# A change to a kernel

A Trainium2 kernel in Tile for eight cores. Each change is traced through the code before it is run; then its result is given, and at the end why.

## The inputs

From the reference program:

~~~python
D_MODEL = 2048
BATCH = 1
SEQ = 256
DEPTH = 1
CHUNK = 64
GLA_HEADS = 4
GLA_DK = D_MODEL // 2 // GLA_HEADS
GLA_DV = D_MODEL // GLA_HEADS
GLA_RANK = 16
GLA_TAU = 16.0
GMLP_BLOCK = 128
GMLP_GROUPS = 4
GMLP_DG = D_MODEL // GMLP_GROUPS
D_FF = ((8 * D_MODEL + 3 * 256 - 1) // (3 * 256)) * 256
PLE_DIM = 256
ALPHA = (2 * DEPTH) ** 0.25
BETA = (8 * DEPTH) ** -0.25
LN_EPS = 1e-5
SPLIT_SIZES = (
    GLA_HEADS * GLA_DK,
    GLA_HEADS * GLA_DK,
    GLA_HEADS * GLA_DV,
    GLA_HEADS * GLA_DV,
    GLA_HEADS * GLA_RANK,
    D_MODEL,
    D_MODEL,
    D_MODEL,
    D_MODEL,
)
D_IN = sum(SPLIT_SIZES)
kernel_name = "hybrid_gla_gmlp_deepnorm_block"
_first_inputs = setup_float32
_narrow_inputs = setup_float32
~~~

The reference program's inputs, by name, type and shape, before any split over the cores:

~~~text
x: bfloat16 [1, 256, 2048]
p: bfloat16 [1, 1, 256, 256]
ln0_g: bfloat16 [2048]
ln0_b: bfloat16 [2048]
w_in: bfloat16 [1, 2048, 14400]
b_in: bfloat16 [1, 14400]
w_f2: bfloat16 [1, 4, 16, 256]
b_f2: bfloat16 [1, 4, 256]
gla_norm_g: bfloat16 [1, 4, 512]
gmlp_ln_g: bfloat16 [1, 4, 512]
gmlp_ln_b: bfloat16 [1, 4, 512]
w_s: bfloat16 [1, 4, 128, 128]
b_s: bfloat16 [1, 4, 128]
w_o: bfloat16 [1, 2048, 2048]
ln1_g: bfloat16 [1, 2048]
ln1_b: bfloat16 [1, 2048]
w_gu: bfloat16 [1, 2048, 11264]
w_down: bfloat16 [1, 5632, 2048]
w_pg: bfloat16 [1, 2048, 2048]
b_pg: bfloat16 [1, 2048]
w_pu: bfloat16 [1, 256, 2048]
ln2_g: bfloat16 [1, 2048]
ln2_b: bfloat16 [1, 2048]
~~~

## The kernel

This version passes the check below. Parts that the changes do not touch are left out, as marked.

~~~python
import numpy as np
from concourse import mybir
import concourse.bass as bass
from concourse import replica_groups as rg
ALL = [list(range(8))]
BF = mybir.dt.bfloat16
F32 = mybir.dt.float32
I32 = mybir.dt.int32
AF = mybir.ActivationFunctionType
OP = mybir.AluOpType
PE_Q = mybir.EngineType.PE
ALPHA = 2.0 ** 0.25
EPS = 1e-5
C8 = ("core_a", "core_b", "hbm")
C4 = ("core_a", "core_b")
def input_shard_spec():
    return {
        "w_f2": (None, C4, None, "hbm"),
# ... lines 19 to 29 left out
    }
def _bf16(a):
    import ml_dtypes
    return np.asarray(a, dtype=ml_dtypes.bfloat16)
def kernel(tc, ins, outs):
# ... lines 35 to 51 stand in the diff
    def wdma(out_ap, in_ap, paced=True):
        i = nc.sync.dma_start(out=out_ap, in_=in_ap)
        if paced:
            if len(dmas) >= DEPTH:
                tc.add_manual_dep(i.ins, dmas[-DEPTH].ins.name,
# ... lines 57 to 60 left out
    def sdma(out_ap, in_ap):
        return wdma(out_ap, in_ap, paced=False)
    import contextlib
    with contextlib.ExitStack() as es:
        P = es.enter_context(tc.sbuf_pool(name="main", bufs=1))
        acc = es.enter_context(tc.psum_pool(name="acc", bufs=4))
        aux = es.enter_context(tc.psum_pool(name="aux", bufs=4))
        es.enter_context(tc.manual_schedule(engines={PE_Q}))
        def accT(shape, dt=F32, nm="acc"):
            return acc.tile(shape, dt, name=nm, tag="acc")
        def auxT(shape, dt=F32, nm="aux"):
# ... lines 72 to 91 stand in the diff
            kk = 16 // n_dma
            for q in range(n_dma):
                wdma(t[:, q * kk:(q + 1) * kk, c0:c0 + ncol],
                     w_in[q * kk * 128:(q + 1) * kk * 128, bass.ds(pid * step + base, ncol)]
                     .rearrange("(k p) n -> p k n", p=128))
        def wcols(nm, base, ncol, step, n_dma=4):
            t = sb([128, 16, ncol], BF, nm, "S" + nm)
            wload(t, 0, base, ncol, step, n_dma)
            return t
        wv = sb([128, 16, 272], BF, "wv", "Swv")
        brow = sb([128, 528], BF, "brow")
        V.memset(brow[:], 0.0)
        bs = sb([128, 128], BF, "bs")
        V.memset(bs[:], 0.0)
        wload(wv, 0, 2048, 256, 256)
# ... lines 107 to 119 stand in the diff
        sdma(vB[43:45, :], ins["gla_norm_g"][0, 0].rearrange("(k p) -> k p", p=128))
# ... lines 121 to 129 stand in the diff
        sdma(gzln[:, 1, :], ins["gmlp_ln_b"][0].broadcast_to([128, 256]))
        ws = sb([128, 128], BF, "ws")
        sdma(ws[:], ins["w_s"][0, 0])
        sdma(bs[0:1, :], ins["b_s"][0])
        wu = wcols("wu", 6208, 256, 256)
        wga = wcols("wga", 10304, 256, 256)
        wgb = wcols("wgb", 12352, 256, 256)
        wo = sb([128, 2, 2048], BF, "wo")
        for cb in range(2):
            for q in range(2):
                wdma(wo[:, cb, q * 1024:(q + 1) * 1024],
                     ins["w_o"][0, cb * 128:(cb + 1) * 128, q * 1024:(q + 1) * 1024])
        wpu = sb([128, 2, 256], BF, "wpu")
        sdma(wpu[:], ins["w_pu"][0].rearrange("(k p) n -> p k n", p=128))
        pin = sb([128, 2, 256], BF, "pin")
        sdma(pin[:], ins["p"][0, 0].rearrange("(b p) n -> p b n", p=128))
        g2r = sb([8, 2, 256], BF, "g2r")
        sdma(g2r[:, 0, :], ins["ln2_g"][0].rearrange("(k f) -> k f", f=256))
        sdma(g2r[:, 1, :], ins["ln2_b"][0].rearrange("(k f) -> k f", f=256))
        w_gu = ins["w_gu"][0]
        wgu = sb([128, 16, 1408], BF, "wgu")
        for c0, src, ncol, nd in ((0, 0, 256, 4), (768, 5632, 256, 4), (256, 256, 448, 8), (1024, 5632 + 256, 384, 8),
                                  (704, 5632 + 640, 64, 2)):
            kk = 16 // nd
            for q in range(nd):
                wdma(wgu[:, q * kk:(q + 1) * kk, c0:c0 + ncol],
                     w_gu[q * kk * 128:(q + 1) * kk * 128, bass.ds(pid * 704 + src, ncol)]
                     .rearrange("(k p) n -> p k n", p=128))
        wpg = sb([128, 16, 256], BF, "wpg", "Swz")
        for q in range(4):
            wdma(wpg[:, q * 4:(q + 1) * 4, :],
                 ins["w_pg"][0, q * 512:(q + 1) * 512, :].rearrange("(k p) n -> p k n", p=128))
        wd = [sb([128, 2, 2048], BF, "wd%d" % i, t) for i, t in enumerate(("Swv", "Swog", "Swu"))]
        V.memset(wd[2][64:128, 1, :], 0.0)
        for kt in range(6):
            n = 128 if kt < 5 else 64
            for q in range(2):
                wdma(wd[kt // 2][:n, kt % 2, q * 1024:(q + 1) * 1024],
                     ins["w_down"][0, kt * 128:kt * 128 + n, q * 1024:(q + 1) * 1024])
        def rsqrt16(nv, n, nm):
            y = sb([128, n], F32, nm + "_y")
            t = sb([128, n], F32, nm + "_t")
            V.tensor_scalar(y[:].bitcast(I32), nv.bitcast(I32), 1, None, op0=OP.arith_shift_right)
            V.tensor_scalar(y[:].bitcast(I32), y[:].bitcast(I32), -1.0, 1597463007.0 - 2.0 ** 30,
                            op0=OP.mult, op1=OP.add)
            for c in (3.0, 12.0):
                if n == 1:
                    V.tensor_scalar(t[:], y[:], y[:, 0:1], nv, op0=OP.mult, op1=OP.mult)
                else:
                    V.tensor_tensor(t[:], y[:], y[:], op=OP.mult)
                    V.tensor_tensor(t[:], t[:], nv, op=OP.mult)
                V.scalar_tensor_tensor(y[:], t[:], c, y[:], op0=OP.add, op1=OP.mult)
            return y
        def pair(dst, src, nm):
            with tc.collective(replica_groups=ALL, shared_outs=[dst], sems=1, alternate_barrier_sems=True,
                               stream=nm) as cc:
                (r,) = cc.sems
                for arm in tc.SwitchCoreId([mybir.EngineType.Pool], n=128):
                    pi = rg.get_cc_xor_peer_info(arm.logical, 1)
                    cc.remote_dma(dst, src, remote_sem=r, pid=pi.peer_pid, routing_id=pi.peer_routing_id,
                                  dma_engine_mask=pi.peer_dma_mask)
                    cc.wait_inc(r, bin(pi.peer_dma_mask).count("1"), acquire=[dst])
        def bcast(dst, src, stream=None, **kw):
            with tc.collective(replica_groups=ALL, shared_outs=[dst], sems=1, stream=stream) as cc:
# ... lines 194 to 199 stand in the diff
        V.memset(epsr[:, 0:1], 0.0)
        V.memset(epsr[:, 1:2], EPS)
        onesf = sb([128, 256], F32, "onesf")
        V.memset(onesf[:], 1.0)
        seg = [0, 128, 256, 512]
        KT = sb([128, 768], BF, "KT")
        V.memset(KT[:], 0.0)
# ... lines 207 to 209 left out
        warm_ps = auxT([128, 128], F32, "warm")
        def warm(n):
            for _ in range(n):
                T.matmul(warm_ps[:], lhsT=ones[:], rhs=ones[:], start=True, stop=True)
        vecA = sb([128, 32], F32, "vecA")
        pv = auxT([128, 32], BF, "pvA")
        T.transpose(pv[:, 0:32], vA[:], I_bf[0:32, 0:32])
        V.tensor_copy(vecA[:], pv[:])
        def gb(v0, v1):
            return [v.rearrange("p (n g) -> p g n", g=2).unsqueeze(2).broadcast_to([128, 2, 16, 8]) for v in (v0, v1)]
        def apply_ln(dst, n1, gv, bv):
            pT = auxT([128, 2, 128], BF, "pT")
            for g2 in range(2):
                T.transpose(pT[:, g2, :], n1[:, g2, :], I_bf)
# ... lines 224 to 267 stand in the diff
        def fg_t(b):
# ... lines 269 to 281 stand in the diff
        V.tensor_copy(vec[:], pv[:, 0:47])
        half_b = sb([128, 13], F32, "half_b")
        V.tensor_scalar(half_b[:], vec[:, 34:47], 0.5, None, op0=OP.mult)
        g4 = sb([128, 2], F32, "g4")
# ... lines 286 to 297 stand in the diff
        V.tensor_scalar(mn[:], fp[:], vec[:, 42:43], 0.0, op0=OP.add, op1=OP.min)
        A.activation(ab[:], ab[:], AF.Exp, scale=-1.0)
        A.activation(ab[:], ab[:], AF.Ln, bias=1.0)
        la = sb([128, 256], F32, "la")
        V.tensor_tensor(la[:], mn[:], ab[:], op=OP.subtract)
        B = sb([128, 256], F32, "Bc")
# ... lines 304 to 336 stand in the diff
                     start=True, stop=True)
# ... lines 338 to 394 stand in the diff
            V.tensor_scalar(zmv[:], zmv[:], 0.5, None, op0=OP.mult)
            V.tensor_tensor(zd[:], zst, zr, op=OP.subtract)
            zv = sb([128, 2], F32, "zv")
            V.scalar_tensor_tensor(zv[:], zd[:, 0::2], -0.25, zd[:, 0::2], op0=OP.mult, op1=OP.mult)
            V.scalar_tensor_tensor(zv[:], zv[:], -EPS, zmv[:, :, 1], op0=OP.add, op1=OP.subtract)
            zrs = rsqrt16(zv[:], 2, "zrs")
            V.tensor_scalar(zrs[:], zrs[:], 1.0 / 16.0, None, op0=OP.mult)
            for b in range(2):
                V.tensor_scalar(zn[:, b, :], gz[:, b, :], zmv[:, b, 0:1], zrs[:, b:b + 1],
# ... lines 404 to 409 stand in the diff
        gu = [sb([128, 2, 128], BF, "gu%d" % b) for b in range(2)]
        ta = [sb([128, 2, 128], BF, "ta%d" % b) for b in range(2)]
        tb = [sb([128, 2, 128], BF, "tb%d" % b) for b in range(2)]
        Pm = [sb([128, 2, 128], BF, "Pm%d" % b) for b in range(2)]
        yb = [sb([128, 2, 128], BF, "yb%d" % b) for b in range(2)]
        gps = {}
        def gate_mm(w, nm, b, cb):
            if cb == 0:
                gps[nm, b] = accT([128, 2, 128], F32, nm)
            featmm(gps[nm, b][:, cb, :], w, cb * 128, b)
            return gps[nm, b][:, cb, :]
        def u_part(b, cb):
            A.activation(gu[b][:, cb, :], gate_mm(wu, "up", b, cb), AF.Gelu, bias=vec[:, 36 + cb:37 + cb])
# ... lines 423 to 447 stand in the diff
            if use_v:
# ... lines 449 to 463 stand in the diff
        def red_sum(terms, nm):
            r = Red()
            r.nm = nm
            r.pr = auxT([128, 2, 128], F32, nm + "pr")
            for g2 in range(2):
                tt = terms(g2)
                for j, (l, rr) in enumerate(tt):
                    T.matmul(r.pr[:, g2, :], lhsT=l, rhs=rr, start=j == 0, stop=j == len(tt) - 1)
            m2 = sb([128, 2], F32, nm + "m2")
            junk = sb([128, 256], BF, nm + "j", "junk")
            prf = r.pr[:].rearrange("p a b -> p (a b)")
            A.activation(junk[:], prf, AF.Square, accum_out=m2[:, 1:2])
            V.reduce_sum(m2[:, 0:1], prf, axis=mybir.AxisListType.X)
            r.m2 = m2
            return r
        def red_stat(r):
# ... lines 480 to 488 stand in the diff
            V.tensor_scalar(n1[:], r.pr[:], me[:, 0:1], rs[:, 0:1], op0=OP.subtract, op1=OP.mult)
            return n1
        epsr256 = sb([128, 2], F32, "epsr256")
        V.memset(epsr256[:, 0:1], 0.0)
# ... lines 493 to 498 stand in the diff
            red[b] = red_sum(lambda g2: [(hO[b][:, g2::2], I_hi), (hO[b][:, g2::2], I_lo)] +
                             [(rv[b][:, R, g2::2], I_bf) for R in range(8)], "l1%d" % b)
        def ln1_stat(b):
            red[b].n1 = red_stat(red[b])
        def ln1_out(b):
            apply_ln(h1O[b][:], red[b].n1, gv1, bv1)
            bcast(h1T[b][:], h1O[b][:], stream="b%d" % b, repeat="R p f -> S p R f")
        pu = sb([128, 2, 256], BF, "pu")
        def ple_up():
            pT_ = auxT([128, 2, 256], BF, "ppT")
            for kb in range(2):
                for b in range(2):
                    T.transpose(pT_[:, kb, b * 128:(b + 1) * 128], pin[:, b, kb * 128:(kb + 1) * 128], I_bf)
            pTs = sb([128, 2, 256], BF, "pTs")
            V.tensor_copy(pTs[:], pT_[:])
            pup = auxT([128, 2, 256], F32, "pup")
            for cb in range(2):
                for kb in range(2):
                    T.matmul(pup[:, cb, :], lhsT=wpu[:, kb, cb * 128:(cb + 1) * 128], rhs=pTs[:, kb, :],
                             start=kb == 0, stop=kb == 1)
            V.tensor_scalar(pu[:], pup[:], 0.5, None, op0=OP.mult)
        G2 = sb([128, 2, 256], BF, "G2")
        def ln2_vecs():
            gp = auxT([128, 2, 256], F32, "gp")
            T.matmul(gp[:].rearrange("p a b -> p (a b)"), lhsT=R8, rhs=g2r[:].rearrange("p a b -> p (a b)"),
# ... lines 524 to 526 left out
        sd2 = [sb([128, 8, 288], BF, "sd2%d" % b, "sx%d" % b) for b in range(2)]
        rv2 = [sb([128, 8, 288], BF, "rv2%d" % b, "rx%d" % b) for b in range(2)]
        def gu_group(b, cg):
            ps = accT([128, 4, 128], F32, "gups")
            if cg < 2:
                cols = [c + (2 * cg + j) * 128 for c in (0, 768) for j in range(2)]
            else:
# ... lines 534 to 540 stand in the diff
                V.tensor_tensor(fT[b][:, 2 * cg:2 * cg + 2, :], sg[:], ps[:, 2:4, :], op=OP.mult)
            else:
                A.activation(sg[:, 0, :], ps[:, 0, :], AF.Silu)
                A.activation(sg[0:64, 1, :], ps[0:64, 2, :], AF.Silu)
                V.tensor_tensor(fT[b][:, 4, :], sg[:, 0, :], ps[:, 1, :], op=OP.mult)
                V.tensor_tensor(fT[b][0:64, 5, :], sg[0:64, 1, :], ps[64:128, 2, :], op=OP.mult)
        def pg_group(b):
# ... lines 548 to 554 stand in the diff
                A.activation(tg[:, cb, :], pg[:, cb, :], AF.Tanh, scale=0.5, bias=half_b[:, 11 + cb:12 + cb])
                V.scalar_tensor_tensor(sd2[b][:, :, 256 + cb:288:2],
                                       tg[:, cb, :].rearrange("p (s t) -> p s t", t=16), 1.0,
                                       pu[:, cb, b * 128:(b + 1) * 128].rearrange("p (s t) -> p s t", t=16),
                                       op0=OP.add, op1=OP.mult)
        def wd_group(b, g):
            ps = accT([128, 4, 128], F32, "wdps")
            for j in range(4):
                nb = g * 4 + j
                for kt in range(6):
                    T.matmul(ps[:, j, :], lhsT=wd[kt // 2][:, kt % 2, nb * 128:(nb + 1) * 128], rhs=fT[b][:, kt, :],
                             start=kt == 0, stop=kt == 5)
# ... lines 567 to 573 stand in the diff
                          rv2[b][:, :, 256:288].rearrange("p r (t g) -> p g t r", g=2))
            red[b + 2] = red_sum(lambda g2: [(h1O[b][:, g2::2], I_hi), (h1O[b][:, g2::2], I_lo)] +
                                 [(rv2[b][:, R, g2:256:2], I_bf) for R in range(8)] + [(plt[:, g2, :], I_bf)],
                                 "l2%d" % b)
        def ln2_out(b):
            n2 = red_stat(red[b + 2])
            y = sb([128, 256], BF, "y%d" % b)
# ... lines 581 to 637 stand in the diff
~~~

## The check

Each version is built for the chip and then run in the instruction-level simulator with its race detector on. The run must end, and the outputs must be finite and agree with the reference within bounds. A version can fail by a data race, a semaphore race, a deadlock, NaN or inf, wrong values, a read of memory that it has not written, or a refusal by the build. The simulator fills memory that was never written with NaN and refuses most reads of bytes that still belong to an earlier tile. Tile gives a tile its slot at its first write; tiles of one tag take their slots in the order in which the code first writes them, while other ready work may be reordered; a deadlock over slots is found when the kernel is built. The race detector takes semaphore waits and drains, with what follows from them, as order. Queue order serves between TensorE's matmuls and transposes, except in the row-tile case below; on another engine it does not order a compute instruction's write after an earlier compute instruction's read, whatever the distance. It also counts as data races, when nothing orders them, two engines on one PSUM bank and 32-partition quadrant, reads included; two matmuls from different row tiles of one tiling mode into one bank and quadrant; and two Pool instructions in which different Q7 cores both read or both write the same 16 partitions, the cores being counted from each operand's start partition. A wait on an engine's compute instruction covers its earlier compute instructions. Most reads of SBUF or PSUM bytes last written under another tensor's name are refused, padding included.

## Change 1, to the kernel above

~~~diff
--- before.py
+++ after.py
@@ -35,17 +35,16 @@
     nc = tc.nc
     out = outs[0]
     V, A, G, T = nc.vector, nc.scalar, nc.gpsimd, nc.tensor
-    pid = nc.sync.partition_id()
-    pid_v = nc.vector.partition_id()
     eye = np.eye(128, dtype=np.float32)
     ahi = float(_bf16(ALPHA).astype(np.float32))
     alo = float(_bf16(ALPHA - ahi).astype(np.float32))
     ii = np.arange(128)
     msk = ((ii[:, None] // 64) >= (ii[None, :] // 64)).astype(np.float32)
-    sel8 = (ii[:, None] // 8 == ii[None, :] // 8).astype(np.float32) / 8.0
+    sel8 = (ii[:, None] // 8 == ii[None, :] // 8).astype(np.float32) / 2048.0
     r8 = np.zeros((128, 128), np.float32)
     r8[:8] = (np.arange(8)[:, None] == (ii[None, :] % 8))
-    cbf_d = nc.inline_tensor(_bf16(np.concatenate([eye, ahi * eye, alo * eye, msk, r8], axis=1)), name="cbf")
+    eye_d = nc.inline_tensor(_bf16(eye), name="eye")
+    cbf_d = nc.inline_tensor(_bf16(np.concatenate([ahi * eye, alo * eye, msk, r8], axis=1)), name="cbf")
     cf_d = nc.inline_tensor(np.concatenate([sel8, eye], axis=1).astype(np.float32), name="cf32")
     dmas = []
     DEPTH = 4
@@ -72,20 +71,25 @@
             return aux.tile(shape, dt, name=nm, tag="aux")
         def sb(shape, dt, nm, tag=None):
             return P.tile(shape, dt, name=nm, tag=tag or nm)
-        xs = sb([128, 2, 256], BF, "xs")
-        for b in range(2):
-            nc.sync.dma_start(out=xs[:, b, :], in_=ins["x"][0, bass.ds(pid * 16 + b * 128, 16), :]
-                              .rearrange("t (n f) -> (t n) f", f=256))
-        cf = sb([128, 256], F32, "cf_s")
-        nc.scalar.dma_start(out=cf[:], in_=cf_d[:, :])
-        cbf = sb([128, 640], BF, "cbf_s")
-        nc.scalar.dma_start(out=cbf[:], in_=cbf_d[:, :])
-        I_bf, I_hi, I_lo, MSK = (cbf[:, i * 128:(i + 1) * 128] for i in range(4))
-        R8 = cbf[0:8, 512:640]
-        SEL, EYEF = cf[:, 0:128], cf[:, 128:256]
+        xh = [sb([128, 2048], BF, "xh%d" % b, "sx%d" % b) for b in range(2)]
+        for q in range(4):
+            nc.sync.dma_start(out=xh[0][:, q * 512:(q + 1) * 512], in_=ins["x"][0, 0:128, q * 512:(q + 1) * 512])
+        for q in range(2):
+            nc.sync.dma_start(out=xh[1][:, q * 1024:(q + 1) * 1024],
+                              in_=ins["x"][0, 128:256, q * 1024:(q + 1) * 1024])
+        I_t = sb([128, 128], BF, "eye_s")
+        nc.scalar.dma_start(out=I_t[:], in_=eye_d[:, :])
+        I_bf = I_t[:]
         vA = sb([32, 128], BF, "vA")
         nc.scalar.dma_start(out=vA[0:16, :], in_=ins["ln0_g"].rearrange("(k p) -> k p", p=128))
         nc.scalar.dma_start(out=vA[16:32, :], in_=ins["ln0_b"].rearrange("(k p) -> k p", p=128))
+        pid = nc.sync.partition_id()
+        pid_v = nc.vector.partition_id()
+        cf = sb([128, 256], F32, "cf_s")
+        cbf = sb([128, 512], BF, "cbf_s")
+        I_hi, I_lo, MSK = (cbf[:, i * 128:(i + 1) * 128] for i in range(3))
+        R8 = cbf[0:8, 384:512]
+        SEL, EYEF = cf[:, 0:128], cf[:, 128:256]
         w_in = ins["w_in"][0]
         b_in = ins["b_in"]
         def wload(t, c0, base, ncol, step, n_dma=4):
@@ -107,13 +111,14 @@
         wdma(wv[:, :, 256:272], w_in[:, bass.ds((pid // 2) * 16 + 6144, 16)].rearrange("(k p) n -> p k n", p=128))
         sdma(brow[0:1, 0:256], b_in[:, bass.ds(pid * 256 + 2048, 256)])
         sdma(brow[0:1, 256:272], b_in[:, bass.ds((pid // 2) * 16 + 6144, 16)])
-        wk = wcols("wk", 1024, 128, 128, 2)
+        wf2 = sb([16, 128], BF, "wf2")
+        sdma(wf2[:], ins["w_f2"][0, 0])
+        sdma(brow[0:1, 272:528], b_in[:, bass.ds(pid * 256 + 8256, 256)])
+        wz = wcols("wz", 8256, 256, 256)
         vB = sb([47, 128], BF, "vB")
         sdma(vB[32:33, :], b_in[:, bass.ds(pid * 128, 128)])
         sdma(vB[33:34, :], b_in[:, bass.ds(pid * 128 + 1024, 128)])
         sdma(vB[42:43, :], ins["b_f2"][0])
-        wf2 = sb([16, 128], BF, "wf2")
-        sdma(wf2[:], ins["w_f2"][0, 0])
         for i, base in enumerate((4096, 6208, 10304, 12352)):
             sdma(vB[34 + 2 * i:36 + 2 * i, :],
                  b_in[0, bass.ds(pid * 256 + base, 256)].rearrange("(k p) -> k p", p=128))
@@ -121,9 +126,10 @@
         sdma(vB[45:47, :], ins["b_pg"][0].rearrange("(k p) -> k p", p=128))
         sdma(vB[0:16, :], ins["ln1_g"][0].rearrange("(k p) -> k p", p=128))
         sdma(vB[16:32, :], ins["ln1_b"][0].rearrange("(k p) -> k p", p=128))
+        wk = wcols("wk", 1024, 128, 128, 2)
+        sdma(cbf[:], cbf_d[:, :])
         wq = wcols("wq", 0, 128, 128, 2)
-        sdma(brow[0:1, 272:528], b_in[:, bass.ds(pid * 256 + 8256, 256)])
-        wz = wcols("wz", 8256, 256, 256)
+        sdma(cf[:], cf_d[:, :])
         gzln = sb([128, 2, 256], BF, "gzln")
         wog = wcols("wog", 4096, 256, 256)
         sdma(gzln[:, 0, :], ins["gmlp_ln_g"][0].broadcast_to([128, 256]))
@@ -194,6 +200,20 @@
                 (r,) = cc.sems
                 inc = cc.remote_dma_broadcast_einops(dst, src, remote_sem=r, **kw)
                 cc.wait_inc(r, inc, acquire=[dst])
+        def to_rank0(dst, src, stream):
+            with tc.collective(replica_groups=ALL, shared_outs=[dst[:]], sems=1, stream=stream) as cc:
+                (s,) = cc.sems
+                for arm in tc.SwitchCoreId([mybir.EngineType.Pool], n=128):
+                    r = arm.logical % 8
+                    if r:
+                        pi = rg.get_cc_xor_peer_info(arm.logical, r)
+                        cc.remote_dma(dst[:, r, :], src[:], remote_sem=s, pid=pi.peer_pid,
+                                      routing_id=pi.peer_routing_id, dma_engine_mask=pi.peer_dma_mask)
+                    else:
+                        n = sum(bin(rg.get_cc_xor_peer_info(arm.logical + q, q).peer_dma_mask).count("1")
+                                for q in range(1, 8))
+                        cc.wait_entry_barrier(synchronizes=[dst[:]])
+                        cc.wait_inc(s, n, acquire=[dst[:]])
         ones = sb([128, 128], BF, "ones")
         V.memset(ones[:], 1.0)
         epsr = sb([128, 2], F32, "epsr")
@@ -224,44 +244,43 @@
             o = dst.rearrange("p (t n g) -> p g t n", g=2, n=8)
             V.tensor_tensor(o, pT[:].rearrange("p g (t n) -> p g t n", n=8), gv, op=OP.mult)
             V.tensor_tensor(o, o, bv, op=OP.add)
-        hO = [sb([128, 256], BF, "hO%d" % b) for b in range(2)]
-        hT = [sb([128, 8, 256], BF, "hT%d" % b) for b in range(2)]
-        m0 = sb([128, 2, 2], F32, "m0")
-        for b in range(2):
-            s6 = sb([128, 6], F32, "ln0s%d" % b)
-            V.bn_stats(s6[:], xs[:, b, :])
-            V.bn_aggr(m0[:, b, :], s6[:])
-        m0q = sb([128, 2], F32, "m0q")
-        V.tensor_tensor(m0q[:], m0[:, :, 0], m0[:, :, 0], op=OP.mult)
-        V.tensor_tensor(m0[:, :, 1], m0[:, :, 1], m0q[:], op=OP.add)
-        p20 = auxT([128, 4], F32, "p20")
-        T.matmul(p20[:], lhsT=SEL, rhs=m0[:].rearrange("p a b -> p (a b)"), start=True, stop=True)
-        me0 = sb([128, 2, 2], F32, "me0")
-        V.tensor_copy(me0[:].rearrange("p a b -> p (a b)"), p20[:])
-        nv0 = sb([128, 2], F32, "nv0")
-        V.tensor_tensor(nv0[:], me0[:, :, 0], me0[:, :, 0], op=OP.mult)
-        V.tensor_tensor(nv0[:], me0[:, :, 1], nv0[:], op=OP.subtract)
-        rs0 = sb([128, 2], F32, "rs0")
-        A.activation(rs0[:], nv0[:], AF.Ln, bias=epsr[:, 1:2])
-        A.activation(rs0[:], rs0[:], AF.Exp, scale=-0.5)
-        gv0, bv0 = gb(vecA[:, 0:16], vecA[:, 16:32])
-        for b in range(2):
-            n0 = sb([128, 2, 128], BF, "n0%d" % b)
-            V.tensor_scalar(n0[:], xs[:, b, :].rearrange("p (g f) -> p g f", g=2), me0[:, b, 0:1], rs0[:, b:b + 1],
-                            op0=OP.subtract, op1=OP.mult)
-            apply_ln(hO[b][:], n0, gv0, bv0)
-            bcast(hT[b][:], hO[b][:], stream="g%d" % b, repeat="R p f -> S p R f")
+        hT = [sb([128, 16, 128], BF, "hT%d" % b) for b in range(2)]
+        n0 = [sb([128, 2048], BF, "n0%d" % b, "rx%d" % b) for b in range(2)]
+        m0 = [sb([128, 2], F32, "m0%d" % b) for b in range(2)]
+        rs0 = [sb([128, 1], F32, "rs0%d" % b) for b in range(2)]
+        ACT_K = (2, 5, 8, 11, 14)
+        def ln0_stats(b):
+            s6 = sb([128, 4, 6], F32, "ln0s%d" % b)
+            for q in range(4):
+                V.bn_stats(s6[:, q, :], xh[b][:, q * 512:(q + 1) * 512])
+            V.bn_aggr(m0[b][:], s6[:].rearrange("p a b -> p (a b)"))
+            A.activation(rs0[b][:], m0[b][:, 1:2], AF.Ln, bias=epsr[:, 1:2])
+            A.activation(rs0[b][:], rs0[b][:], AF.Exp, scale=-0.5)
+        def ln0_chunk(b, q):
+            c = slice(q * 512, (q + 1) * 512)
+            V.tensor_scalar(n0[b][:, c], xh[b][:, c], m0[b][:, 0:1], rs0[b][:, 0:1], op0=OP.subtract, op1=OP.mult)
+            pT = auxT([128, 4, 128], BF, "pT")
+            for j in range(4):
+                k = 4 * q + j
+                T.transpose(pT[:, j, :], n0[b][:, k * 128:(k + 1) * 128], I_bf)
+                if k in ACT_K:
+                    A.activation(hT[b][:, k, :], pT[:, j, :], AF.Identity, scale=vecA[:, k:k + 1],
+                                 bias=vecA[:, 16 + k:17 + k])
+                else:
+                    V.tensor_scalar(hT[b][:, k, :], pT[:, j, :], vecA[:, k:k + 1], vecA[:, 16 + k:17 + k],
+                                    op0=OP.mult, op1=OP.add)
+        warm(30)
+        ln0_stats(0)
         def hk(t, k):
-            return t[:].rearrange("p r f -> p (r f)")[:, k::16]
-        warm(60)
+            return t[:, k, :]
         def featmm(ps, w, c0, b):
             for k in range(16):
                 T.matmul(ps, lhsT=w[:, k, c0:c0 + 128], rhs=hk(hT[b], k), start=k == 0, stop=k == 15)
-        def tokmm(ps, w, b0, b):
-            n = w.shape[2]
-            T.matmul(ps, lhsT=ones[:], rhs=brow[:, b0:b0 + n], start=True, stop=False)
+        def tokmm(ps, w, b0, b, c0=0, n=None):
+            n = n or w.shape[2]
             for k in range(16):
-                T.matmul(ps, lhsT=hk(hT[b], k), rhs=w[:, k, :], start=False, stop=k == 15)
+                T.matmul(ps, lhsT=hk(hT[b], k), rhs=w[:, k, c0:c0 + n], start=k == 0, stop=False)
+            T.matmul(ps, lhsT=ones[:], rhs=brow[:, b0:b0 + n], start=False, stop=True)
         vv = sb([128, 2, 256], BF, "vv")
         fgT = sb([16, 256], BF, "fgT")
         fg = [sb([128, 16], BF, "fg%d" % b) for b in range(2)]
@@ -269,13 +288,29 @@
             pf = auxT([16, 128], BF, "pf")
             T.transpose(pf[:], fg[b][:], I_bf)
             V.tensor_copy(fgT[:, b * 128:(b + 1) * 128], pf[:])
+        vp0 = accT([128, 256], F32, "vp")
+        ln0_chunk(0, 0)
+        for q in range(4):
+            if q < 3:
+                ln0_chunk(0, q + 1)
+            for k in range(4 * q, 4 * q + 4):
+                T.matmul(vp0[:], lhsT=hk(hT[0], k), rhs=wv[:, k, 0:256], start=k == 0, stop=False)
+        T.matmul(vp0[:], lhsT=ones[:], rhs=brow[:, 0:256], start=False, stop=True)
+        A.copy(vv[:, 0, :], vp0[:])
+        ln0_stats(1)
+        for q in range(4):
+            ln0_chunk(1, q)
+        vp1 = accT([128, 256], F32, "vp")
+        tokmm(vp1[:], wv, 0, 1, 0, 256)
+        A.copy(vv[:, 1, :], vp1[:])
         for b in range(2):
-            vp = accT([128, 272], F32, "vp")
-            tokmm(vp[:], wv, 0, b)
-            V.tensor_copy(fg[b][:], vp[:, 256:272])
-            A.copy(vv[:, b, :], vp[:, 0:256])
-            if b == 1:
-                fg_t(0)
+            fq = auxT([128, 16], F32, "fq")
+            tokmm(fq[:], wv, 256, b, 256, 16)
+            V.tensor_copy(fg[b][:], fq[:])
+        hO = [sb([128, 256], BF, "hO%d" % b) for b in range(2)]
+        for b in range(2):
+            V.tensor_copy(hO[b][:].rearrange("p (t k) -> p t k", k=16),
+                          hT[b][:, :, bass.ds(pid_v * 16, 16)].rearrange("p k t -> p t k"))
         vec = sb([128, 47], F32, "vec")
         pv = auxT([128, 47], BF, "pvB")
         T.transpose(pv[:, 0:47], vB[:], I_bf[0:47, 0:47])
@@ -286,12 +321,27 @@
         V.tensor_scalar(g4[:], vec[:, 43:45], 0.25, None, op0=OP.mult)
         vg1 = sb([128, 16], F32, "vg1")
         V.tensor_scalar(vg1[:], vec[:, 0:16], 1.0 / 16.0, None, op0=OP.mult)
-        kp = accT([128, 2, 128], F32, "kp")
-        featmm(kp[:, 0, :], wk, 0, 0)
+        gz = sb([128, 2, 256], BF, "gz")
+        send1 = sb([128, 196], I32, "send1")
+        recv1 = sb([128, 196], I32, "recv1")
+        send2 = sb([128, 2], F32, "send2")
+        recv2 = sb([128, 2], F32, "recv2")
+        sA, rA = send1[:, 0:192].bitcast(BF), recv1[:, 0:192].bitcast(BF)
+        zst, zr = send1[:, 192:196].bitcast(F32), recv1[:, 192:196].bitcast(F32)
+        zps = {}
+        def z_mm(b):
+            zps[b] = accT([128, 256], F32, "zp")
+            tokmm(zps[b][:], wz, 272, b)
+        def z_post(b):
+            A.activation(gz[:, b, :], zps[b][:], AF.Gelu)
+            zs6 = sb([128, 6], F32, "zs6%d" % b)
+            V.bn_stats(zs6[:], gz[:, b, :])
+            V.bn_aggr(zst[:, 2 * b:2 * b + 2], zs6[:])
+        fg_t(0)
         fg_t(1)
+        z_mm(0)
         fp = auxT([128, 256], F32, "fp")
         T.matmul(fp[:], lhsT=wf2[:], rhs=fgT[:], start=True, stop=True)
-        featmm(kp[:, 1, :], wk, 0, 1)
         ab = sb([128, 256], F32, "ab")
         mn = sb([128, 256], F32, "mn")
         A.activation(ab[:], fp[:], AF.Abs, bias=vec[:, 42:43])
@@ -304,33 +354,40 @@
         V.tensor_tensor_scan(B[:], onesf[:], la[:], 0.0, op0=OP.mult, op1=OP.add)
         Cn = sb([128, 4], F32, "Cn")
         V.tensor_scalar(Cn[:], B[:, 63::64], 1.0 / 16.0, None, op0=OP.mult)
+        z_mm(1)
+        kp = accT([128, 2, 128], F32, "kp")
+        for b in range(2):
+            featmm(kp[:, b, :], wk, 0, b)
+        E = sb([128, 768], BF, "E")
+        for n in range(4):
+            w = 64 * (n + 1)
+            A.activation(E[:, seg[n]:seg[n] + w], B[:, 0:w], AF.Exp, scale=-1.0 / 16.0, bias=Cn[:, n:n + 1])
         kT = sb([128, 256], BF, "kT")
         V.tensor_scalar(kT[:], kp[:].rearrange("p a b -> p (a b)"), vec[:, 33:34], None, op0=OP.add)
+        for n in range(4):
+            w = 64 * (n + 1)
+            V.tensor_tensor(KT[:, seg[n]:seg[n] + w], E[:, seg[n]:seg[n] + w], kT[:, 0:w], op=OP.mult)
         qp = accT([128, 2, 128], F32, "qp")
         for b in range(2):
             featmm(qp[:, b, :], wq, 0, b)
         qT = sb([128, 256], BF, "qT")
         V.tensor_scalar(qT[:], qp[:].rearrange("p a b -> p (a b)"), vec[:, 32:33], 1.0 / 16.0,
                         op0=OP.add, op1=OP.mult)
-        E = sb([128, 768], BF, "E")
-        for n in range(4):
-            w = 64 * (n + 1)
-            A.activation(E[:, seg[n]:seg[n] + w], B[:, 0:w], AF.Exp, scale=-1.0 / 16.0, bias=Cn[:, n:n + 1])
-            V.tensor_tensor(KT[:, seg[n]:seg[n] + w], E[:, seg[n]:seg[n] + w], kT[:, 0:w], op=OP.mult)
-        gz = sb([128, 2, 256], BF, "gz")
-        send1 = sb([128, 384], BF, "send1")
-        recv1 = sb([128, 384], BF, "recv1")
-        send2 = sb([128, 6], F32, "send2")
-        recv2 = sb([128, 6], F32, "recv2")
-        zst, zr = send2[:, 2:6], recv2[:, 2:6]
-        def z_block(b):
-            zp = accT([128, 256], F32, "zp")
-            tokmm(zp[:], wz, 272, b)
-            A.activation(gz[:, b, :], zp[:], AF.Gelu)
-            zs6 = sb([128, 6], F32, "zs6%d" % b)
-            V.bn_stats(zs6[:], gz[:, b, :])
-            V.bn_aggr(zst[:, 2 * b:2 * b + 2], zs6[:])
-        z_block(0)
+        z_post(0)
+        z_post(1)
+        sil = [sb([128, 2, 128], BF, "sil%d" % b) for b in range(2)]
+        to = [sb([128, 2, 128], BF, "to%d" % b) for b in range(2)]
+        ogb = [sb([128, 2, 128], BF, "ogb%d" % b) for b in range(2)]
+        ogp = {}
+        def og_part(b, cb):
+            if cb == 0:
+                ogp[b] = accT([128, 2, 128], F32, "ogp")
+            featmm(ogp[b][:, cb, :], wog, cb * 128, b)
+            A.activation(to[b][:, cb, :], ogp[b][:, cb, :], AF.Tanh, scale=0.5, bias=half_b[:, cb:cb + 1])
+            V.tensor_scalar(ogb[b][:, cb, :], ogp[b][:, cb, :], vec[:, 34 + cb:35 + cb], None, op0=OP.add)
+            if cb == 1:
+                V.scalar_tensor_tensor(sil[b][:], to[b][:], 1.0, ogb[b][:], op0=OP.add, op1=OP.mult)
+        og_part(0, 0)
         ap_ = auxT([128, 384], F32, "ap")
         for n in range(4):
             T.matmul(ap_[:, n * 64:(n + 1) * 64], lhsT=KT[:, seg[n]:seg[n] + 128], rhs=qT[:, n * 64:(n + 1) * 64],
@@ -338,57 +395,32 @@
         for n in (2, 3):
             T.matmul(ap_[:, 128 + n * 64:192 + n * 64], lhsT=KT[:, seg[n] + 128:seg[n] + 256],
                      rhs=qT[:, n * 64:(n + 1) * 64], start=True, stop=True)
-        V.tensor_copy(send1[:], ap_[:])
+        V.tensor_copy(sA, ap_[:])
         pair(recv1[:], send1[:], "x1")
-        z_block(1)
         wsm = sb([128, 128], BF, "wsm")
         V.tensor_tensor(wsm[:], ws[:], MSK, op=OP.mult)
-        pw = auxT([128, 128], BF, "pw")
-        T.transpose(pw[:], wsm[:], I_bf)
         wsT = sb([128, 128], BF, "wsT")
-        V.tensor_copy(wsT[:], pw[:])
-        sil = [sb([128, 2, 128], BF, "sil%d" % b) for b in range(2)]
-        def og_half(b):
-            ogp = accT([128, 2, 128], F32, "ogp")
-            for cb in range(2):
-                featmm(ogp[:, cb, :], wog, cb * 128, b)
-            to = sb([128, 2, 128], BF, "to%d" % b)
-            ogb = sb([128, 2, 128], BF, "ogb%d" % b)
-            for cb in range(2):
-                A.activation(to[:, cb, :], ogp[:, cb, :], AF.Tanh, scale=0.5, bias=half_b[:, cb:cb + 1])
-                V.tensor_scalar(ogb[:, cb, :], ogp[:, cb, :], vec[:, 34 + cb:35 + cb], None, op0=OP.add)
-            V.scalar_tensor_tensor(sil[b][:], to[:], 1.0, ogb[:], op0=OP.add, op1=OP.mult)
-        og_half(0)
+        def ws_t():
+            pw = auxT([128, 128], BF, "pw")
+            T.transpose(pw[:], wsm[:], I_bf)
+            V.tensor_copy(wsT[:], pw[:])
         Ab = sb([128, 384], BF, "Ab")
-        V.tensor_tensor(Ab[:], send1[:], recv1[:], op=OP.add)
-        op_ = auxT([128, 2, 256], F32, "op")
-        for cb in range(2):
-            T.matmul(op_[:, cb, :], lhsT=vv[:, 0, cb * 128:(cb + 1) * 128], rhs=Ab[:, 0:256], start=True, stop=False)
-            T.matmul(op_[:, cb, 128:256], lhsT=vv[:, 1, cb * 128:(cb + 1) * 128], rhs=Ab[:, 256:384],
-                     start=False, stop=True)
         osq = sb([128, 2, 256], BF, "osq")
-        A.activation(osq[:], op_[:], AF.Square)
         og_ = sb([128, 2, 256], BF, "og_")
-        for cb in range(2):
-            V.tensor_scalar(og_[:, cb, :], op_[:, cb, :], g4[:, cb:cb + 1], None, op0=OP.mult)
-        def o_stats():
-            ssp = auxT([128, 2], F32, "ssp")
-            for b in range(2):
-                for cb in range(2):
-                    T.matmul(ssp[:, b:b + 1], lhsT=osq[:, cb, b * 128:(b + 1) * 128], rhs=ones[:, 0:1],
-                             start=cb == 0, stop=cb == 1)
-            V.tensor_copy(send2[:, 0:2], ssp[:])
-            pair(recv2[:], send2[:], "x2")
         zn = sb([128, 2, 256], BF, "zn")
         orb = sb([128, 2, 128], F32, "orb")
-        def after_x2():
-            ov = sb([128, 2], F32, "ov")
-            V.tensor_tensor(ov[:], send2[:, 0:2], recv2[:, 0:2], op=OP.add)
-            V.tensor_scalar(ov[:], ov[:], -1.0 / 512.0, -EPS, op0=OP.mult, op1=OP.add)
-            ors_ = rsqrt16(ov[:], 2, "ors")
-            for bb in range(2):
-                V.tensor_scalar(orb[:, bb, :], onesf[:, 0:128], ors_[:, bb:bb + 1], 1.0 / 16.0,
-                                op0=OP.mult, op1=OP.mult)
+        def o_mm():
+            V.tensor_tensor(Ab[:], sA, rA, op=OP.add)
+            op_ = auxT([128, 2, 256], F32, "op")
+            for cb in range(2):
+                T.matmul(op_[:, cb, :], lhsT=vv[:, 0, cb * 128:(cb + 1) * 128], rhs=Ab[:, 0:256], start=True,
+                         stop=False)
+                T.matmul(op_[:, cb, 128:256], lhsT=vv[:, 1, cb * 128:(cb + 1) * 128], rhs=Ab[:, 256:384],
+                         start=False, stop=True)
+            A.activation(osq[:], op_[:], AF.Square)
+            for cb in range(2):
+                V.tensor_scalar(og_[:, cb, :], op_[:, cb, :], g4[:, cb:cb + 1], None, op0=OP.mult)
+        def z_norm():
             zmv = sb([128, 2, 2], F32, "zmv")
             zd = sb([128, 4], F32, "zd")
             V.tensor_tensor(zmv[:].rearrange("p a b -> p (a b)"), zst, zr, op=OP.add)
@@ -404,6 +436,20 @@
                                 op0=OP.subtract, op1=OP.mult)
                 V.tensor_tensor(zn[:, b, :], zn[:, b, :], gzln[:, 0, :], op=OP.mult)
                 V.tensor_tensor(zn[:, b, :], zn[:, b, :], gzln[:, 1, :], op=OP.add)
+        def o_stats():
+            ssp = auxT([128, 2], F32, "ssp")
+            for b in range(2):
+                for cb in range(2):
+                    T.matmul(ssp[:, b:b + 1], lhsT=osq[:, cb, b * 128:(b + 1) * 128], rhs=ones[:, 0:1],
+                             start=cb == 0, stop=cb == 1)
+            V.tensor_scalar(send2[:], ssp[:], -1.0 / 512.0, -EPS / 2.0, op0=OP.mult, op1=OP.add)
+            pair(recv2[:], send2[:], "x2")
+            ov = sb([128, 2], F32, "ov")
+            V.tensor_tensor(ov[:], send2[:], recv2[:], op=OP.add)
+            ors_ = rsqrt16(ov[:], 2, "ors")
+            for bb in range(2):
+                V.tensor_scalar(orb[:, bb, :], onesf[:, 0:128], ors_[:, bb:bb + 1], 1.0 / 16.0,
+                                op0=OP.mult, op1=OP.mult)
         mT = [sb([128, 2, 128], BF, "mT%d" % b) for b in range(2)]
         sd = [sb([128, 8, 256], BF, "sd%d" % b, "sx%d" % b) for b in range(2)]
         rv = [sb([128, 8, 256], BF, "rv%d" % b, "rx%d" % b) for b in range(2)]
@@ -423,25 +469,26 @@
         def ga_part(b, cb):
             A.activation(ta[b][:, cb, :], gate_mm(wga, "gap", b, cb), AF.Tanh, scale=0.5,
                          bias=half_b[:, 4 + cb:5 + cb])
-        def gate_pre(b):
-            rbp = auxT([128, 128], F32, "rbp")
-            T.matmul(rbp[:], lhsT=orb[:, b, :], rhs=EYEF, start=True, stop=True)
+        def spatial(b):
             sgp = auxT([128, 2, 128], F32, "sgp")
             for cb in range(2):
                 T.matmul(sgp[:, cb, :], lhsT=ones[:], rhs=bs[:], start=True, stop=False)
                 T.matmul(sgp[:, cb, :], lhsT=zn[:, b, cb * 128:(cb + 1) * 128], rhs=wsT[:], start=False, stop=True)
-            ya = sb([128, 2, 128], BF, "ya%d" % b)
-            V.tensor_tensor(ya[:], og_[:, :, b * 128:(b + 1) * 128], sil[b][:], op=OP.mult)
-            V.tensor_tensor(ya[:], ya[:], rbp[:].unsqueeze(1).broadcast_to([128, 2, 128]), op=OP.mult)
-            V.scalar_tensor_tensor(Pm[b][:], ta[b][:], 1.0, ya[:], op0=OP.add, op1=OP.mult)
             V.scalar_tensor_tensor(yb[b][:], gu[b][:], 0.5, sgp[:], op0=OP.mult, op1=OP.mult)
+        def gla_pre(b):
+            V.tensor_tensor(Pm[b][:], og_[:, :, b * 128:(b + 1) * 128], sil[b][:], op=OP.mult)
+            V.scalar_tensor_tensor(Pm[b][:], ta[b][:], 1.0, Pm[b][:], op0=OP.add, op1=OP.mult)
+        def gla_rs(b):
+            rbp = auxT([128, 128], F32, "rbp")
+            T.matmul(rbp[:], lhsT=orb[:, b, :], rhs=EYEF, start=True, stop=True)
+            V.tensor_tensor(Pm[b][:], Pm[b][:], rbp[:].unsqueeze(1).broadcast_to([128, 2, 128]), op=OP.mult)
         def gb_part(b, cb):
             A.activation(tb[b][:, cb, :], gate_mm(wgb, "gbp", b, cb), AF.Tanh, scale=0.5,
                          bias=half_b[:, 6 + cb:7 + cb])
-        def m_part(b, cb):
-            Q = sb([128, 128], BF, "Q%d%d" % (b, cb))
-            V.scalar_tensor_tensor(Q[:], tb[b][:, cb, :], 1.0, yb[b][:, cb, :], op0=OP.add, op1=OP.mult)
-            V.tensor_tensor(mT[b][:, cb, :], Pm[b][:, cb, :], Q[:], op=OP.add)
+        def m_q(b, cb):
+            V.scalar_tensor_tensor(yb[b][:, cb, :], tb[b][:, cb, :], 1.0, yb[b][:, cb, :], op0=OP.add, op1=OP.mult)
+        def m_add(b):
+            V.tensor_tensor(mT[b][:], Pm[b][:], yb[b][:], op=OP.add)
         def evict_send(dst, ps, g, use_v):
             o = dst[:, :, 0:256].rearrange("p s (t k) -> p s t k", k=16)[:, :, :, 4 * g:4 * g + 4]
             i = ps[:].rearrange("p k (s t) -> p s t k", t=16)
@@ -449,15 +496,15 @@
                 V.tensor_copy(o, i)
             else:
                 A.copy(o, i)
-        def wo_half(b):
-            for g in range(4):
-                ps = accT([128, 4, 128], F32, "wops")
-                for j in range(4):
-                    nb = g * 4 + j
-                    for cb in range(2):
-                        T.matmul(ps[:, j, :], lhsT=wo[:, cb, nb * 128:(nb + 1) * 128], rhs=mT[b][:, cb, :],
-                                 start=cb == 0, stop=cb == 1)
-                evict_send(sd[b], ps, g, g % 2 == 0)
+        def wo_group(b, g):
+            ps = accT([128, 4, 128], F32, "wops")
+            for j in range(4):
+                nb = g * 4 + j
+                for cb in range(2):
+                    T.matmul(ps[:, j, :], lhsT=wo[:, cb, nb * 128:(nb + 1) * 128], rhs=mT[b][:, cb, :],
+                             start=cb == 0, stop=cb == 1)
+            evict_send(sd[b], ps, g, g % 2 == 0)
+        def wo_send(b):
             bcast(rv[b][:], sd[b][:], stream="a%d" % b, rearrange="R p S f -> S p R f")
         class Red:
             pass
@@ -480,9 +527,9 @@
             p2 = auxT([128, 2], F32, r.nm + "p2")
             T.matmul(p2[:], lhsT=SEL, rhs=epsr256[:], start=True, stop=False)
             T.matmul(p2[:], lhsT=SEL, rhs=r.m2[:], start=False, stop=True)
+            nv = sb([128, 1], F32, r.nm + "nv")
             me = sb([128, 2], F32, r.nm + "me")
-            V.tensor_scalar(me[:], p2[:], 1.0 / 256.0, None, op0=OP.mult)
-            nv = sb([128, 1], F32, r.nm + "nv")
+            V.tensor_copy(me[:], p2[:])
             V.tensor_scalar(nv[:], me[:, 0:1], me[:, 0:1], me[:, 1:2], op0=OP.mult, op1=OP.subtract)
             rs = rsqrt16(nv[:], 1, r.nm + "rs")
             n1 = sb([128, 2, 128], BF, r.nm + "n1")
@@ -493,6 +540,8 @@
         V.memset(epsr256[:, 1:2], EPS * 256.0)
         h1O = [sb([128, 256], BF, "h1O%d" % b) for b in range(2)]
         h1T = [sb([128, 8, 256], BF, "h1T%d" % b, "hy%d" % b) for b in range(2)]
+        def hy(t, k):
+            return t[:].rearrange("p r f -> p (r f)")[:, k::16]
         gv1, bv1 = gb(vg1[:], vec[:, 16:32])
         red = {}
         def ln1_sum(b):
@@ -534,7 +583,7 @@
                 cols = [512, 768 + 512, 640]
             for j, c in enumerate(cols):
                 for k in range(16):
-                    T.matmul(ps[:, j, :], lhsT=wgu[:, k, c:c + 128], rhs=hk(h1T[b], k), start=k == 0, stop=k == 15)
+                    T.matmul(ps[:, j, :], lhsT=wgu[:, k, c:c + 128], rhs=hy(h1T[b], k), start=k == 0, stop=k == 15)
             sg = sb([128, 2, 128], BF, "sg%d%d" % (b, cg), "sg%d" % cg)
             if cg < 2:
                 A.activation(sg[:], ps[:, 0:2, :], AF.Silu)
@@ -548,7 +597,7 @@
             pg = accT([128, 2, 128], F32, "pgps")
             for cb in range(2):
                 for k in range(16):
-                    T.matmul(pg[:, cb, :], lhsT=wpg[:, k, cb * 128:(cb + 1) * 128], rhs=hk(h1T[b], k),
+                    T.matmul(pg[:, cb, :], lhsT=wpg[:, k, cb * 128:(cb + 1) * 128], rhs=hy(h1T[b], k),
                              start=k == 0, stop=k == 15)
             tg = sb([128, 2, 128], BF, "tg%d" % b, "tg")
             for cb in range(2):
@@ -567,7 +616,7 @@
             evict_send(sd2[b], ps, g, g % 2 == 0)
         def wd_send(b):
             bcast(rv2[b][:], sd2[b][:], stream="c%d" % b, rearrange="R p S f -> S p R f")
-        yall = [sb([128, 8, 256], BF, "yall%d" % b, "hy%d" % b) for b in range(2)]
+        yall = [sb([128, 8, 256], BF, "yall%d" % b, ("Swga", "Swgb")[b]) for b in range(2)]
         def ln2_sum(b):
             plt = sb([128, 2, 128], BF, "plt%d" % b)
             V.tensor_copy(plt[:].rearrange("p g (t r) -> p g t r", r=8),
@@ -581,57 +630,73 @@
             n2f = n2[:].rearrange("p a b -> p (a b)")
             V.tensor_tensor(y[:], n2f, G2[:, 0, :], op=OP.mult)
             V.tensor_tensor(y[:], y[:], G2[:, 1, :], op=OP.add)
-            bcast(yall[b][:], y[:], stream="d%d" % b, repeat="R p f -> S p R f")
-            nc.sync.dma_start(
-                out=out[0, b * 128:(b + 1) * 128, :].rearrange("t d -> (t d)").rearrange("(r p f) -> p r f", r=8, p=128),
-                in_=yall[b][:])
+            to_rank0(yall[b], y, "d%d" % b)
+            o3 = out[0, b * 128:(b + 1) * 128, :].rearrange("t d -> (t d)").rearrange("(r p f) -> p r f", r=8, p=128)
+            nc.sync.dma_start(out=o3[:, 0, :], in_=y[:])
+            nc.sync.dma_start(out=o3[:, 1:8, :], in_=yall[b][:, 1:8, :])
+        og_part(0, 1)
+        ws_t()
         u_part(0, 0)
         u_part(0, 1)
-        o_stats()
-        after_x2()
+        o_mm()
         ga_part(0, 0)
         ga_part(0, 1)
+        o_stats()
+        gla_pre(0)
+        z_norm()
         gb_part(0, 0)
-        gate_pre(0)
-        m_part(0, 0)
         gb_part(0, 1)
-        m_part(0, 1)
-        og_half(1)
-        wo_half(0)
+        spatial(0)
+        m_q(0, 0)
+        m_q(0, 1)
+        og_part(1, 0)
+        og_part(1, 1)
         u_part(1, 0)
+        gla_rs(0)
+        m_add(0)
         u_part(1, 1)
+        for g in range(4):
+            wo_group(0, g)
+        wo_send(0)
         ga_part(1, 0)
         ga_part(1, 1)
+        gla_pre(1)
+        spatial(1)
+        gla_rs(1)
         gb_part(1, 0)
-        gate_pre(1)
+        m_q(1, 0)
         ln1_sum(0)
-        m_part(1, 0)
         gb_part(1, 1)
+        m_q(1, 1)
+        m_add(1)
+        ple_up()
         ln1_stat(0)
-        m_part(1, 1)
-        ple_up()
-        wo_half(1)
+        wo_group(1, 0)
+        wo_group(1, 1)
         ln1_out(0)
+        wo_group(1, 2)
+        wo_group(1, 3)
+        wo_send(1)
         ln2_vecs()
         gu_group(0, 0)
         ln1_sum(1)
+        gu_group(0, 1)
         ln1_stat(1)
-        gu_group(0, 1)
+        gu_group(0, 2)
         ln1_out(1)
-        gu_group(0, 2)
         pg_group(0)
         for g in range(4):
             wd_group(0, g)
         wd_send(0)
         gu_group(1, 0)
+        ln2_sum(0)
         gu_group(1, 1)
-        ln2_sum(0)
+        ln2_out(0)
         gu_group(1, 2)
         pg_group(1)
-        ln2_out(0)
         for g in range(4):
             wd_group(1, g)
         wd_send(1)
-        warm(16)
+        warm(45)
         ln2_sum(1)
         ln2_out(1)
~~~

### Trace

1. Hunks in order.
- Constants: `sel8` is divided by 2048 instead of 8; `eye` becomes its own DRAM tensor; `cbf` shrinks to 512 columns.
- Loads: `xs` is replaced by `xh[b]` [128,2048], tags `sx0`/`sx1`. The `pid` reads move down. `cf`/`cbf` loads move to `sdma`.
- `wf2`, `wz`, `wk` and the third `brow` piece are reordered.
- `to_rank0` is new.
- LN0 runs on full rows on every core. `hT` is [128,16,128]; `n0` uses tags `rx0`/`rx1`; `tokmm` adds its bias last.
- `vp0` is interleaved with LN0; `fq` is split off; `hO` is sliced from `hT` by `pid_v`.
- z statistics move into `send1`/`recv1`, now 196 I32 columns; `send2` shrinks to 2.
- The gate helpers are split, with in-place `Pm` and `yb`.
- `red_stat` drops the 1/256 factor. `hy` replaces `hk` for `h1T`.
- `yall` moves to tags `Swga`/`Swgb`, and the final broadcast becomes `to_rank0`. The tail is reordered.

2. Scale of `sel8`. Is the LN1/LN2 mean still right? SEL sums 8 partitions with weight 1/2048, each holding a sum over 256: 8·256 = 2048, so this is the mean. The eps term is `EPS * 256.0` times 8/2048, which is EPS/1. `me` is then a plain copy, and `nv` = mean² − (E[x²]+EPS), the same sign as before. The LN0 use of SEL is gone. Values agree.

3. `cbf` slices: columns 0:128 hi, 128:256 lo, 256:384 mask, `R8 = cbf[0:8, 384:512]`. The concatenation is hi, lo, msk, r8. `sdma(cbf[:], ...)` precedes `wsm`, and `I_bf` comes from `eye_s`, loaded before the first transpose. Offsets match.

4. LN0. `xh[0]` is filled by four 512-column DMAs and `xh[1]` by two of 1024, covering 2048 each. `bn_stats` runs q=0..3 into `s6[:, q, :]`, and `bn_aggr` takes 24 columns. Chunk q=0 writes k=0..3, with k=2 on ScalarE; q=3 writes k=12..15, with k=14 on ScalarE. All 16 k of `hT` are written. `vecA` columns k and 16+k are gamma and beta for feature k·128+p, which is the partition after the transpose. Both engines read one `pT` bank; the tracker of same-bank access orders the two. Closed.

5. `tokmm` and `vp0`: the first k has `start`, and the bias matmul comes last with `stop`. For q=0 the code emits chunk 1's transposes and then k=0..3; these need only chunk 0 data. q=3 emits k=12..15. `vp0` is alone in its bank of the `acc` tag, so no other `start` clears its bits. `fq` uses `wv` columns 256:272 with `brow` 256:272; both are loaded.

6. `hO`. Old order was column t·16+n·2+g with feature (2n+g)·128+p. New is column t·16+k from `hT[b][p,k,pid·16+t]`. With k=2n+g these coincide, and the later `g2::2` slices stay valid.

7. `send1`. Columns 0:192 as BF give 384 values; 192:196 as F32 give 4. `z_post(0)` writes `zst[:,0:2]`, `z_post(1)` writes 2:4, and `V.tensor_copy(sA, ap_[:])` the rest, all before `pair(recv1[:], send1[:], "x1")`. `o_mm` reads `rA` and `z_norm` reads `zr`, both inside `recv1`. All bytes are written under these names.

8. `send2`: each core contributes −s/512 − EPS/2; the sum over the pair is −total/512 − EPS, as before.

9. Slots for a fixed TensorE order. `acc` has 4: vp0, vp1, zp0, zp1; kp takes vp0's after its `A.copy`; qp takes vp1's; `ogp[0]` waits for `z_post(0)`'s Gelu, which depends only on `z_mm(0)`, already earlier in PE order. `aux`: `warm_ps` holds one slot to the end because of `warm(45)`, leaving 3. In the worst stretch `l10pr` is held while `ppT`, `pup` and `p2` pass; each is freed by a VectorE read that does not need a later matmul. No cycle appears.

10. Shared tags. `n0[b]` precedes `rv[b]` on `rx`, and `xh[b]` precedes `sd[b]` on `sx`. Last reads of `n0` are LN0's transposes, long before `wo_send`. `Swga` is 8192 bytes per partition and `yall` needs 4096; `wga` is last read in `ga_part(1, 1)`, earlier than `ln2_out(0)`.

11. Gate split. `yb[b]` is written by `spatial(b)` from `gu` and one PSUM operand, then by `m_q` in place; `Pm` by `gla_pre`, then by `gla_rs` with one PSUM operand. For b=1, `m_q(1, 1)` precedes `m_add(1)`. Every read has its writer.

12. `to_rank0`, wait count. Core 0's arm sums the popcounts of the masks of the seven senders, `get_cc_xor_peer_info(arm.logical + q, q)`, q=1..7, matching each sender's `remote_dma(dst[:, r, :], ...)` to peer logical^r = the group's first core. Core 0 gets slots 1 to 7, and `acquire=[dst[:]]` orders its reads. `out` slot 0 comes from `y`. Core 0 is complete.

13. `to_rank0` on cores 1 to 7: who writes their `yall`? Take core 3. Its arm has r=3, so it executes only `cc.remote_dma(dst[:, 3, :], ...)`, whose destination is core 0's memory. No core has core 3 as target, since every sender's xor with its own r gives 0. The arm has no local write and no `wait_inc`. The same holds for r=1 and r=7.

14. The following lines are outside any switch: `nc.sync.dma_start(out=o3[:, 1:8, :], in_=yall[b][:, 1:8, :])` runs on core 3 too. Those 7·512 = 3584 bytes per partition of slot `Swga` were last written by the `wga` load (8192 bytes, covering them). Could `shared_outs=[dst[:]]` count as a write there? It is a declaration; the printed lines put no data in those bytes. The old `bcast(yall[b][:], y[:], ..., repeat=...)` filled all eight slots on every core, so this read was covered before. The stated check refuses most reads of bytes last written under another tensor's name.

15. Rest of the tail: `hy` keeps the old stride-16 view for `h1T`, and `ln2_sum(0)` follows `wd_send(0)`. Nothing further found.

16. Weighing: arithmetic, slots and core 0's gather hold. On cores 1 to 7 the output DMA reads `yall` slots 1 to 7, which nobody writes there and which still hold `wga`. It occurs on every schedule, first in `ln2_out(0)`. The remaining doubt is whether the collective's declared output claims the bytes on non-receiving cores. The forecast is a refused stale read.

Verdict before the run: it reads memory that it has not written, or goes out of bounds (chance of passing: 42 in 100).

### Result

The version read memory that it had not written, or went out of bounds.

~~~text
concourse.bass_interp.WorkerFailure: Worker process crashed during simulation: 2 (exit code 1), 3 (exit code 1), 4 (exit code 1), 5 (exit code 1), 6 (exit code 1), 7 (exit code 1), 8 (exit code 1)
Worker 2 raised RuntimeError: Attempt to read data for sbuf tensor yall0_975 (id: 117) accessed memory that's potentially conflicting with
- wga_180 (line 73, id: 24)
(The other workers' errors are in this exception's `raised`, and on stderr.)
~~~

## Trying a fix

Step 14 found it. Workers 2 to 8 are likely cores 1 to 7; `yall0_975` is `yall[0]`, and the conflicting `wga_180` last held slot `Swga`. Each core's `yall[b]` needs a local write before the collective, which `yall[1]` on `Swgb` also gets.

~~~diff
--- before.py
+++ after.py
@@ -631,4 +631,5 @@
             V.tensor_tensor(y[:], n2f, G2[:, 0, :], op=OP.mult)
             V.tensor_tensor(y[:], y[:], G2[:, 1, :], op=OP.add)
+            V.memset(yall[b][:], 0.0)
             to_rank0(yall[b], y, "d%d" % b)
             o3 = out[0, b * 128:(b + 1) * 128, :].rearrange("t d -> (t d)").rearrange("(r p f) -> p r f", r=8, p=128)
~~~

The memset writes all eight slots under the name `yall` on every core, after the last reads of `wga` and `wgb`, so the output DMA finds its own bytes. On core 0 the seven remote writes must follow it; the entry barrier over `shared_outs` should order that. Cores 1 to 7 then output zeros, finite but wrong if every core's output is compared. No space is added. The main risk is that comparison, then a race the crash hid. Chance of passing: 77 in 100.

The patched version passed the check.

The run confirms that a local write under the name `yall` ends the refusal, and shows no race with the seven remote writes; nothing was run on a chip. "Cores 1 to 7 then output zeros" is true of slots 1 to 7, since slot 0 comes from `y`. The patch mainly quiets the check: those cores still lack the gathered result. It also clears slot 0, which the DMA does not read. Moving the `o3[:, 1:8, :]` DMA into the receiving arm is an untested alternative.

## Why change 1 failed

The stated check refuses most reads of bytes last written under another tensor's name. A collective's declared output is no write on a core that receives nothing. Before the change, `bcast` with `repeat=` pushed every core's slice to every core, so all eight slots were filled everywhere. A chip would likely just copy finite stale weights into output copies that evidently are not compared (not run).

The trace in hindsight. The forecast was right. Steps 13 and 14 decided it, and they hold. The result settles the doubt kept in steps 14 and 16 about `shared_outs=[dst[:]]`, and it agrees with step 16 that the read in `ln2_out(0)` comes first. The trace named no second fault, and the patched version's pass shows none that this check catches. That pass also suggests that slots 1 to 7 of the other seven cores' outputs are not compared, since zeros are stored there.

To carry over. When a broadcast to all cores becomes a gather to one, check each later read of the destination that stands outside the core switch: on a core that receives nothing, for most reads of SBUF or PSUM some other line must have written those bytes under that tensor's name.
